# Gate phase reworked so that the sigmoid, the embedding product and the new residual stream are formed in the PSUM banks, with its semaphores recounted

A Trainium2 kernel in raw Bass, reviewed for correctness before it was run.

## The reference

~~~python
import math
import jax, jax.numpy as jnp
from jax import lax
import numpy as np
D_MODEL = 1024
BATCH = 1
SEQ = 512
DEPTH = 2
CHUNK = 64
N_MIXERS = 2
N_A = (DEPTH + 1) // 2
N_B = DEPTH // 2
N_HEADS_A = 16
HEAD_DIM_A = D_MODEL // N_HEADS_A
Q_BLOCK = 128
D_RNN = D_MODEL
N_BLOCKS_B = 8
BLOCK_B = D_RNN // N_BLOCKS_B
CONV_B = 4
LRU_C = 8.0
D_FF = 2816
CONV_F = 3
D_PLE = 256
LN_EPS = 1e-5
ALPHA = (2.0 * DEPTH) ** 0.25
BETA = (8.0 * DEPTH) ** -0.25
kernel_name = "fox_rglru_deepnorm_convffn_hybrid"
def layer_norm(x, g, b):
    xf = x.astype(jnp.float32)
    mu = jnp.mean(xf, axis=-1, keepdims=True)
    xc = xf - mu
    var = jnp.mean(xc * xc, axis=-1, keepdims=True)
    y = xc * lax.rsqrt(var + LN_EPS) * g.astype(jnp.float32) + b.astype(jnp.float32)
    return y.astype(x.dtype)
def causal_dwconv(x, w, b):
    k, c = w.shape
    y = lax.conv_general_dilated(
        x, w[:, None, :].astype(x.dtype), window_strides=(1,), padding=[(k - 1, 0)],
        dimension_numbers=("NWC", "WIO", "NWC"), feature_group_count=c)
    return y + b.astype(x.dtype)
def forgetting_attention(x, w_in, b_f, w_out):
    bsz, s, _ = x.shape
    h, dh = N_HEADS_A, HEAD_DIM_A
    proj = x @ w_in
    q, k, v, fg = jnp.split(proj, [D_MODEL, 2 * D_MODEL, 3 * D_MODEL], axis=-1)
    q = q.reshape(bsz, s, h, dh).transpose(0, 2, 1, 3)
    k = k.reshape(bsz, s, h, dh).transpose(0, 2, 1, 3)
    v = v.reshape(bsz, s, h, dh).transpose(0, 2, 1, 3)
    log_f = jax.nn.log_sigmoid((fg + b_f).astype(jnp.float32))
    c = jnp.cumsum(log_f, axis=1).transpose(0, 2, 1)
    n_blk = s // Q_BLOCK
    qb = q.reshape(bsz, h, n_blk, Q_BLOCK, dh).transpose(2, 0, 1, 3, 4)
    cb = c.reshape(bsz, h, n_blk, Q_BLOCK).transpose(2, 0, 1, 3)
    pos_k = jnp.arange(s)
    scale = 1.0 / math.sqrt(dh)
    def one_block(args):
        q_i, c_i, i = args
        logits = jnp.einsum("bhqd,bhkd->bhqk", q_i, k).astype(jnp.float32) * scale
        logits = logits + c_i[..., None] - c[:, :, None, :]
        pos_q = i * Q_BLOCK + jnp.arange(Q_BLOCK)
        mask = pos_k[None, :] <= pos_q[:, None]
        logits = jnp.where(mask, logits, -jnp.inf)
        probs = jax.nn.softmax(logits, axis=-1)
        return jnp.einsum("bhqk,bhkd->bhqd", probs.astype(v.dtype), v)
    o = lax.map(one_block, (qb, cb, jnp.arange(n_blk)))
    o = o.transpose(1, 0, 3, 2, 4).reshape(bsz, s, D_MODEL)
    return o @ w_out
def rglru_block(x, w_in, conv_w, conv_b, w_a, b_a, w_i, b_i, lam, w_out):
    bsz, s, _ = x.shape
    proj = x @ w_in
    xb, gb = jnp.split(proj, [D_RNN], axis=-1)
    xb = causal_dwconv(xb, conv_w, conv_b)
    xh = xb.reshape(bsz, s, N_BLOCKS_B, BLOCK_B)
    r = jax.nn.sigmoid(jnp.einsum("bsnc,ncd->bsnd", xh, w_a) + b_a).reshape(bsz, s, D_RNN)
    ig = jax.nn.sigmoid(jnp.einsum("bsnc,ncd->bsnd", xh, w_i) + b_i).reshape(bsz, s, D_RNN)
    log_a = -LRU_C * r.astype(jnp.float32) * jax.nn.softplus(-lam.astype(jnp.float32))
    a = jnp.exp(log_a)
    mult = jnp.sqrt(-jnp.expm1(2.0 * log_a))
    u = mult * (ig * xb).astype(jnp.float32)
    def combine(left, right):
        a1, b1 = left
        a2, b2 = right
        return a1 * a2, a2 * b1 + b2
    _, hseq = lax.associative_scan(combine, (a, u), axis=1)
    y = hseq.astype(x.dtype) * jax.nn.gelu(gb)
    return y @ w_out
def conv_ffn(x, w_up, conv_w, conv_b, w_down):
    hdn = x @ w_up
    hdn = causal_dwconv(hdn, conv_w, conv_b)
    val, gate = jnp.split(hdn, [D_FF], axis=-1)
    return (jax.nn.gelu(gate) * val) @ w_down
def setup_inputs(seed: int = 0) -> dict:
    key = jax.random.key(seed)
    ks = jax.random.split(key, 32)
    f32 = jnp.float32
    nrm = lambda k, shape, sc: jax.random.normal(k, shape, f32) * sc
    x = nrm(ks[0], (BATCH, SEQ, D_MODEL), 1.0)
    p = nrm(ks[1], (DEPTH, BATCH, SEQ, D_PLE), 1.0)
    col_scale = jnp.concatenate([
        jnp.ones((2 * D_MODEL,), f32),
        jnp.full((D_MODEL,), BETA, f32),
        jnp.full((N_HEADS_A,), 0.1, f32)])
    a_w_in = nrm(ks[2], (N_A, D_MODEL, 3 * D_MODEL + N_HEADS_A), D_MODEL ** -0.5) * col_scale
    a_b_f = jnp.linspace(1.0, 6.0, N_HEADS_A, dtype=f32)[None, :] + nrm(ks[3], (N_A, N_HEADS_A), 0.1)
    a_w_out = nrm(ks[4], (N_A, D_MODEL, D_MODEL), D_MODEL ** -0.5 * BETA)
    b_w_in = nrm(ks[5], (N_B, D_MODEL, 2 * D_RNN), D_MODEL ** -0.5)
    b_conv_w = nrm(ks[6], (N_B, CONV_B, D_RNN), CONV_B ** -0.5)
    b_conv_b = nrm(ks[7], (N_B, D_RNN), 0.02)
    b_w_a = nrm(ks[8], (N_B, N_BLOCKS_B, BLOCK_B, BLOCK_B), BLOCK_B ** -0.5)
    b_b_a = nrm(ks[9], (N_B, N_BLOCKS_B, BLOCK_B), 0.02)
    b_w_i = nrm(ks[10], (N_B, N_BLOCKS_B, BLOCK_B, BLOCK_B), BLOCK_B ** -0.5)
    b_b_i = nrm(ks[11], (N_B, N_BLOCKS_B, BLOCK_B), 0.02)
    a_pow_c = jax.random.uniform(ks[12], (N_B, D_RNN), f32, 0.9, 0.999)
    a_base = a_pow_c ** (1.0 / LRU_C)
    b_lam = jnp.log(a_base) - jnp.log1p(-a_base)
    b_w_out = nrm(ks[13], (N_B, D_RNN, D_MODEL), D_RNN ** -0.5 * BETA)
    f_w_up = nrm(ks[14], (DEPTH, D_MODEL, 2 * D_FF), D_MODEL ** -0.5)
    f_conv_w = nrm(ks[15], (DEPTH, CONV_F, 2 * D_FF), CONV_F ** -0.5)
    f_conv_b = nrm(ks[16], (DEPTH, 2 * D_FF), 0.02)
    f_w_down = nrm(ks[17], (DEPTH, D_FF, D_MODEL), D_FF ** -0.5 * BETA)
    ln1_g = 1.0 + nrm(ks[18], (DEPTH, D_MODEL), 0.02)
    ln1_b = nrm(ks[19], (DEPTH, D_MODEL), 0.02)
    ln2_g = 1.0 + nrm(ks[20], (DEPTH, D_MODEL), 0.02)
    ln2_b = nrm(ks[21], (DEPTH, D_MODEL), 0.02)
    ple_w = nrm(ks[22], (DEPTH, D_PLE, D_MODEL), D_PLE ** -0.5 * BETA)
    ple_gate_w = nrm(ks[23], (DEPTH, D_MODEL, D_MODEL), D_MODEL ** -0.5)
    ple_gate_b = nrm(ks[24], (DEPTH, D_MODEL), 0.02)
    return {"x": x, "p": p,
            "a_w_in": a_w_in, "a_b_f": a_b_f, "a_w_out": a_w_out,
            "b_w_in": b_w_in, "b_conv_w": b_conv_w, "b_conv_b": b_conv_b,
            "b_w_a": b_w_a, "b_b_a": b_b_a, "b_w_i": b_w_i, "b_b_i": b_b_i,
            "b_lam": b_lam, "b_w_out": b_w_out,
            "f_w_up": f_w_up, "f_conv_w": f_conv_w, "f_conv_b": f_conv_b, "f_w_down": f_w_down,
            "ln1_g": ln1_g, "ln1_b": ln1_b, "ln2_g": ln2_g, "ln2_b": ln2_b,
            "ple_w": ple_w, "ple_gate_w": ple_gate_w, "ple_gate_b": ple_gate_b}
def reference(x, p, a_w_in, a_b_f, a_w_out,
              b_w_in, b_conv_w, b_conv_b, b_w_a, b_b_a, b_w_i, b_b_i, b_lam, b_w_out,
              f_w_up, f_conv_w, f_conv_b, f_w_down,
              ln1_g, ln1_b, ln2_g, ln2_b,
              ple_w, ple_gate_w, ple_gate_b):
    for i in range(DEPTH):
        j = i // N_MIXERS
        if i % N_MIXERS == 0:
            m = forgetting_attention(x, a_w_in[j], a_b_f[j], a_w_out[j])
        else:
            m = rglru_block(x, b_w_in[j], b_conv_w[j], b_conv_b[j], b_w_a[j], b_b_a[j],
                            b_w_i[j], b_b_i[j], b_lam[j], b_w_out[j])
        x = layer_norm(ALPHA * x + m, ln1_g[i], ln1_b[i])
        ff = conv_ffn(x, f_w_up[i], f_conv_w[i], f_conv_b[i], f_w_down[i])
        x = layer_norm(ALPHA * x + ff, ln2_g[i], ln2_b[i])
        gate = jax.nn.sigmoid(x @ ple_gate_w[i] + ple_gate_b[i])
        x = x + gate * (p[i] @ ple_w[i])
    return x
_drawn_inputs = setup_inputs
def setup_inputs(seed=0):
    import zlib
    import numpy as np
    out = dict(_drawn_inputs(seed))
    spreads = {}
    factors = {'b_conv_b': 2.724, 'b_b_a': 64.0, 'b_b_i': 52.981, 'f_conv_b': 6.27, 'ple_gate_b': 8.0}
    for name, (base, spread) in spreads.items():
        noise = np.random.default_rng([zlib.crc32(name.encode()), seed]).standard_normal(out[name].shape)
        drawn = base * np.exp(spread * noise) if base else spread * noise
        out[name] = __import__('jax').numpy.asarray(drawn.astype(out[name].dtype))
    for name, factor in factors.items():
        out[name] = (out[name] * factor).astype(out[name].dtype)
    return out
~~~

## The kernel before

This version passed the check below.

Parts that the change does not touch are left out, as marked.

~~~python
from contextlib import ExitStack
import concourse.bass as bass
from concourse import mybir
F32 = mybir.dt.float32
F32R = mybir.dt.float32r
BF16 = mybir.dt.bfloat16
ALU = mybir.AluOpType
ACT = mybir.ActivationFunctionType
AX_X = mybir.AxisListType.X
P = 128
SEQ = 512
D_MODEL = 1024
DEPTH = 2
HEADS = 16
HEAD_DIM = D_MODEL // HEADS
D_FF = 2816
D_PLE = 256
CONV_F = 3
CONV_B = 4
LN_EPS = 1e-5
ALPHA = (2.0 * DEPTH) ** 0.25
KT = D_MODEL // P
FT = D_FF // P
PAIRS = HEADS // 2
PLE_TILES = D_PLE // P
QT = SEQ // P
UNIT = KT * P
OUT_TOGETHER = 5
SHIFT_TILES = 3
SLOTS = 4
TURN_AT = 2
FIRST_AT = (1, 1, 4, 5, 6)
SECOND_AT = (0, 1, 3, 4, 5)
GATES_AT = (1, 4)
PARTS_AT = 4
PLE_AT = (1, 3)
EMB_READ = (0, 3, 5, 6, 7, 8, 8, 8, 8, 8)
MASKED = -3.0e38
LOG1P_TERMS = [1.0 / (2 * n + 1) for n in range(9)]
COLS = {}
# ... lines 41 to 51 left out
N_COLS = _columns()
# ... lines 53 to 87 left out
def hybrid_trunk_kernel(nc, xT, pT, w_square, w_down, w_forget, b_forget, w_lru, columns, outT):
    phases = plan()
    with ExitStack() as ctx:
        def sem(name):
            return ctx.enter_context(nc.semaphore(name))
        start = (nc.sbuf_base + 63) // 64 * 64
        size = 207 * 1024
        ctx.enter_context(nc.sbuf_tensor("arena", [P, size // 4], F32))
# ... lines 96 to 174 left out
        a = [next_at]
        next_hi = place("next_hi", [P, KT, SEQ], F32R, a)
        next_lo = place("next_lo", [P, KT, SEQ], F32R, a)
        banks = [ctx.enter_context(nc.psum_tensor(f"bank{n}", [P, SEQ], F32)) for n in range(8)]
        c_dram = nc.dram_tensor("forget_rows", (HEADS, 2, SEQ), F32, kind="Internal").ap()
# ... lines 180 to 184 left out
        consts_set = sem("consts_set")
        x_hi_ready, x_lo_ready = sem("x_hi_ready"), sem("x_lo_ready")
        mix_hi_ready, mix_lo_ready = sem("mix_hi_ready"), sem("mix_lo_ready")
        fg_done, fg_chan, fg_turned, fg_abs, fg_exp, fg_steps, fg_summed, fg_rows = (
            sem(n) for n in ("fg_done", "fg_chan", "fg_turned", "fg_abs", "fg_exp", "fg_steps", "fg_summed",
                             "fg_rows"))
        fg_stored, row_loaded = sem("fg_stored"), sem("row_loaded")
        q_read, q_ready, kv_read, k_ready = sem("q_read"), sem("q_ready"), sem("kv_read"), sem("k_ready")
        vt_done, vt_read = sem("vt_done"), sem("vt_read")
        s_done, max_ready, exp_ready, probs_ready = (sem("s_done"), sem("max_ready"), sem("exp_ready"),
                                                     sem("probs_ready"))
        pt_done, pt_read, pv_done = sem("pt_done"), sem("pt_read"), sem("pv_done")
        o_read = sem("o_read")
        tile_read = {n: sem(f"{n}_read") for n in phases if n not in ("qkv", "rg")}
        part_sum, shift_done, shift_ready, parts_ready, sum_ready, mean_done, var_done, var_ready = (
            sem(n) for n in ("part_sum", "shift_done", "shift_ready", "parts_ready", "sum_ready", "mean_done",
                             "var_done", "var_ready"))
        dev_ready, diag_ready, spread_done, scaled = (
            sem(n) for n in ("dev_ready", "diag_ready", "spread_done", "scaled"))
        dist_ready, square_done = sem("dist_ready"), sem("square_done")
        conv_first, conv_done, gelu_done, h_ready, h_hi_ready, h_lo_ready = (
            sem(n) for n in ("conv_first", "conv_done", "gelu_done", "h_ready", "h_hi_ready", "h_lo_ready"))
        p_loaded, p_hi_ready, p_lo_ready, gated, emb_added = (
            sem(n) for n in ("p_loaded", "p_hi_ready", "p_lo_ready", "gated", "emb_added"))
        lru_w_loaded = [sem(f"lru_w_loaded{n}") for n in range(2)]
        lam_exp, lam_abs = sem("lam_exp"), sem("lam_abs")
        rg_first, rg_conv, rg_gates, rg_sig, rg_sqrt, rg_gelu, rg_y = (
            sem(n) for n in ("rg_first", "rg_conv", "rg_gates", "rg_sig", "rg_sqrt", "rg_gelu", "rg_y"))
        rg_x_read, rg_g_read, emb_done = sem("rg_x_read"), sem("rg_g_read"), sem("emb_done")
        stored = sem("stored")
        block = ctx.enter_context(nc.Block())
        def unit_start(widths, r):
            return sum(widths[:r % 3])
        def one(t, m):
            return t[:, m, :] if isinstance(m, int) else t[:, bass.ds(m, 1), :].rearrange("p a n -> p (a n)")
        def next_tiles(r):
            return ((), (0,), (1,), (2, 3))[r]
        @block.sync
        def _(sp):
            for n in range(KT // 4):
                sp.dma_start(x[:, 2 * n:2 * n + 2, :], xT[:, 2 * n:2 * n + 2, :]).then_inc(x_loaded[n], 16)
            square_first = [0]
            for name, ph in phases.items():
                base = square_first[0]
                n = len(ph.slots)
                with sp.Fori(0, ph.iters) as i:
                    for r, s in enumerate(ph.slots):
                        sp.wait_ge(unit_split, ph.slot_free(i, r))
                        w = ph.widths[r]
                        if name.startswith("down"):
                            c = unit_start(ph.widths, r)
                            src = w_down[bass.ds(i * (n // 3) + (int(name[-1]) * KT + r // 3), 1), :, c:c + w]
                        else:
                            src = w_square[bass.ds(i * n + (base + r), 1), :, :]
                        sp.dma_start(stage[:, s, 0:w],
                                     src.rearrange("a p n -> (a p) n")).then_inc(unit_loaded[s], 16)
                    if name == "rg":
                        for half in range(2):
                            sp.wait_ge(rg_gates, i * 2 + (half + 1))
                            sp.dma_start(w_ai[:, half, :], w_lru[bass.ds(i * 2 + half, 1), :, :]
                                         .rearrange("a p n -> (a p) n")).then_inc(lru_w_loaded[half], 16)
                if not name.startswith("down"):
                    square_first[0] += ph.iters * n
            for m in range(KT):
                sp.wait_ge(emb_added, 4 + KT + m + 1)
                sp.dma_start(outT[m], x[:, m, :]).then_inc(stored, 16)
            sp.wait_ge(stored, 16 * KT)
        @block.gpsimd
        def _(pool):
            pool.sem_inc(unit_split, SLOTS)
            pool.memset(waiter[:], 0.0)
            pool.memset(shift_of[:], 1.0 / (SHIFT_TILES * P))
            pool.memset(mean_of[:], 1.0 / D_MODEL)
            pool.memset(less_shift[:], -1.0 / P)
            pool.memset(ident[:], 1.0)
            pool.memset(ident_bf[:], 1.0)
            pool.memset(mask_bf[:], 0.0)
            pool.memset(up_to[:], 1.0)
            pool.drain()
            pool.memset(q_a[HEAD_DIM:HEAD_DIM + 2, :, :].bitcast(F32), 1.0)
            pool.drain()
            for m in (ident, ident_bf):
                pool.affine_select(out=m[:], in_=m[:], compare_op=ALU.is_equal, fill=0.0, base=0,
                                   pattern=[[-1, P]], channel_multiplier=1)
            pool.affine_select(out=up_to[:, 0:P], in_=up_to[:, 0:P], compare_op=ALU.is_ge, fill=0.0, base=0,
                               pattern=[[1, P]], channel_multiplier=-1)
            pool.affine_select(out=mask_bf[:], in_=mask_bf[:], compare_op=ALU.is_ge, fill=MASKED, base=0,
                               pattern=[[-1, P]], channel_multiplier=1)
            pool.drain()
            pool.sem_inc(consts_set, 1)
            for ph in phases.values():
                with pool.Fori(0, ph.iters) as i:
                    for r, s in enumerate(ph.slots):
                        w = ph.widths[r]
                        pool.wait_ge(unit_loaded[s], ph.fills(i, r) * 16)
                        pool.wait_ge(unit_used, ph.slot_free(i, r))
                        pool.tensor_tensor(waiter[:], waiter[:], waiter[:], ALU.mult)
                        pool.drain()
                        pool.tensor_scalar(w_hi[:, s, 0:w], stage[:, s, 0:w], 1.0, 0.0, ALU.mult, ALU.add)
                        pool.drain()
                        pool.tensor_tensor(w_lo[:, s, 0:w], stage[:, s, 0:w], w_hi[:, s, 0:w].bitcast(F32),
                                           ALU.subtract).then_inc(unit_split, 1)
        @block.tensor
        def _(pe):
            pe.sem_inc(unit_used, SLOTS)
            def unit_ready(ph, i, r):
                pe.wait_ge(unit_split, ph.done(i, r))
            def three(out, s, c, m_hi, m_lo, first, last):
                pe.matmul(out, w_hi[:, s, c:c + P], m_hi, start=first, stop=False)
                pe.matmul(out, w_hi[:, s, c:c + P], m_lo, start=False, stop=False)
                return pe.matmul(out, w_lo[:, s, c:c + P], m_hi, start=False, stop=last)
            def whole_tile(ph, i, r, bank, hi, lo, beside={}):
                unit_ready(ph, i, r)
# ... lines 298 to 305 left out
            def token_sums(c, src, weights, start, stop):
                for t in range(QT):
                    mm = pe.matmul(banks[6][:, c + t:c + t + 1], src[:, t * P:(t + 1) * P], weights,
                                   start=start and t == 0, stop=stop, skip_group_check=True)
                return mm
            def norm_parts(n, step):
                if step == 0:
# ... lines 313 to 352 left out
            S_AT = [(3, 384), (4, 0), (3, 0), (2, 0)]
# ... lines 354 to 371 left out
            PT_AT = [(5, 0), (6, 0), (5, 0), (5, 256)]
# ... lines 373 to 400 left out
            def head(j, h, at):
# ... lines 402 to 407 left out
                return {k: (lambda todo=todo: [step() for step in todo]) for k, todo in beside.items()}
            pe.wait_ge(x_lo_ready, KT)
            project(0, 0, 0, {1: turn_forget})
            project(0, 1, 1, {3: sum_forget})
# ... lines 412 to 421 left out
            EARLY_OUT = [(k, r) for r in range(3) for k in range(KT - 1)]
# ... lines 423 to 438 left out
            def square_phase(name, hi, lo, hi_ready, lo_ready, count, together, wide, between=None,
# ... lines 440 to 446 left out
                for k, r, part in steps:
                    if (k, r) in started:
                        continue
                    if k == 0 and part == high:
                        unit_ready(ph, 0, r)
                        pe.wait_ge(tile_read[name], r + 1)
                        if bank_free is not None:
                            bank_free(r)
                    if (k, part) not in waited:
                        waited.add((k, part))
                        pe.wait_ge(hi_ready if part == high else lo_ready, count + k + 1)
                    s, c = ph.slots[r], k * P
                    if part == high:
# ... lines 460 to 467 left out
                with pe.Fori(1, ph.iters) as i:
                    for r in range(4):
                        pe.wait_ge(tile_read[name], i * 4 + (r + 1))
                        whole_tile(ph, i, r, r, hi, lo, beside_last if r == 3 else {})
            def down_tile(name, layer, i, half, beside={}):
                ph = phases[name]
                pe.wait_ge(tile_read[name], i * 2 + (half + 1))
                k = 0
                for part in range(3):
# ... lines 477 to 491 left out
            def ple_tiles(name, layer, a, b):
                ph = phases[name]
                for m in range(a, b):
# ... lines 495 to 498 left out
                    if m >= 4:
                        pe.wait_ge(tile_read[name], m - 3)
                    for k in range(PLE_TILES):
                        mm = three(banks[2 + m % 4][:], ph.slots[r], (c * 2 + k) * P, p_hi[:, k, :], p_lo[:, k, :],
# ... lines 503 to 507 left out
                if b == KT:
                    pe.wait_ge(tile_read[name], KT - 2)
            def rest_of_layer(layer):
                square_phase(f"out{layer}", mix_hi, mix_lo, mix_hi_ready, mix_lo_ready, layer * KT,
# ... lines 512 to 516 left out
                square_phase(f"up{layer}", x_hi, x_lo, x_hi_ready, x_lo_ready, (layer * 3 + 1) * KT, KT, 3)
                pe.wait_ge(tile_read[f"up{layer}"], 4 + 2 * FT - 2)
                down_rounds(f"down{layer}", layer, 0, KT // 4)
                norm_shift(2 * layer + 1)
# ... lines 521 to 543 left out
            def rg_round(i, first):
                for r in range(4):
                    if first:
                        pe.wait_ge(tile_read["gate0"], 4 + KT - 3 + r)
                    if r == 0 and first:
                        pe.wait_ge(x_lo_ready, 3 * KT + 1)
                    pe.wait_ge((rg_x_read, rg_g_read)[r // 2], i * 2 + (r % 2 + 1))
                    beside = {}
                    if first and r == 0:
                        beside = {k: (lambda k=k: pe.wait_ge(x_lo_ready, 3 * KT + k + 2)) for k in range(KT - 1)}
                    if r == 2:
                        beside = {GATES_AT[half]: (lambda half=half: rg_gate_products(i, half)) for half in range(2)}
# ... lines 556 to 561 left out
        def _(dve):
# ... lines 563 to 578 left out
            def norm_tile(n, m):
                xm = x[:, m, :]
                dve.tensor_tensor(dist[:, m % 2, :], xm, shift[:], ALU.subtract).then_inc(dist_ready, 1)
            def layer_norm(n, layer, g):
                def center(m):
# ... lines 584 to 592 left out
                dve.tensor_tensor(norm_stat[:, QT:2 * QT], banks[6][:, QT:2 * QT], norm_stat[:, 0:QT],
                                  ALU.subtract).then_inc(var_ready, 1)
                dve.wait_ge(dev_ready, n + 1)
                dve.reciprocal(norm_stat[:, 0:QT], norm_stat[:, QT:2 * QT])
# ... lines 597 to 604 left out
                for m in range(KT + 1):
# ... lines 606 to 609 left out
                    if m > 0:
                        dve.wait_ge(x_hi_ready, (x_round[0] * KT) + m)
                        dve.tensor_tensor(x_lo[:, m - 1, :], x[:, m - 1, :], x_hi[:, m - 1, :].bitcast(F32),
                                          ALU.subtract).then_inc(x_lo_ready, 1)
                    if m + 4 < KT:
                        center(m + 4)
# ... lines 616 to 618 left out
            def residual_phase(name, n, per_round, units):
                ph = phases[name]
                def residual(i, r, add_from, add_to):
# ... lines 622 to 624 left out
                    dve.scalar_tensor_tensor(xm, xm, ALPHA, banks[r][:], ALU.mult,
                                             ALU.add).then_inc(tile_read[name], 1)
                    dve.drain()
                    if add_from is not None:
# ... lines 629 to 655 left out
            for m in range(KT):
                dve.wait_ge(x_hi_ready, m + 1)
                dve.tensor_tensor(x_lo[:, m, :], x[:, m, :], x_hi[:, m, :].bitcast(F32),
                                  ALU.subtract).then_inc(x_lo_ready, 1)
            x_round[0] = 1
            dve.wait_ge(fg_done, 1)
            dve.tensor_scalar(z_chan[:], banks[5][0:HEADS, :], bf[:, 0:1], None, ALU.add).then_inc(fg_chan, 1)
            z, e, r0, r1, acc, minus_log = (fg[:, n, :] for n in range(6))
            dve.wait_ge(fg_turned, 1)
# ... lines 665 to 670 left out
            dve.drain()
            dve.scalar_tensor_tensor(minus_log, acc, 2.0, z, ALU.mult, ALU.add).then_inc(fg_steps, 1)
            lz, le, l0, l1, l2 = (lam4[:, n, :] for n in range(5))
            c = COLS["rg_lam"]
# ... lines 675 to 718 left out
            def mixed(j):
                dve.wait_ge(mix_hi_ready, j + 1)
                lo = mix_lo[:, bass.ds(j, 1), :].rearrange("p a n -> p (a n)")
                hi = mix_hi[:, bass.ds(j, 1), :].rearrange("p a n -> p (a n)")
                dve.tensor_tensor(lo, banks[7][:], hi.bitcast(F32), ALU.subtract)
                dve.drain()
                dve.sem_inc(mix_lo_ready, 1)
# ... lines 726 to 731 left out
            dve.tensor_tensor(c_rows[:, 1, :], banks[7][0:HEADS, :], c_rows[:, 0, :].bitcast(F32),
                              ALU.subtract).then_inc(fg_rows, 1)
            keys_low(0)
            dve.wait_ge(lam_exp, 1)
            log1p_twice(l0, le, l1, l1, l2)
            dve.tensor_scalar(lz, lz, 0.0, 4.0, ALU.max, ALU.mult)
            dve.drain()
            dve.scalar_tensor_tensor(lam4[:, 5, :], l2, 8.0, lz, ALU.mult, ALU.add)
            dve.drain()
            dve.tensor_scalar(lz, lam4[:, 5, :], -2.0, None, ALU.mult).then_inc(lam_abs, 1)
# ... lines 742 to 755 left out
            def conv_ffn(layer):
                name = f"up{layer}"
                base = COLS["conv", layer]
                with dve.Fori(0, FT // 2) as i:
                    for half in range(2):
                        for part in (1, 0):
                            r = half * 2 + part
                            c = (i * 4 + r) * (CONV_F + 1) + base
                            t = tmp[:, r, :]
                            dve.wait_ge(conv_first, layer * 2 * FT + i * 4 + (half * 2 + (2 - part)))
                            dve.scalar_tensor_tensor(t[:, 1:SEQ], banks[r][:, 0:SEQ - 1], cols[:, bass.ds(c + 1, 1)],
                                                     t[:, 1:SEQ], ALU.mult, ALU.add)
                            dve.drain()
                            dve.scalar_tensor_tensor(t[:, 2:SEQ], banks[r][:, 0:SEQ - 2], cols[:, bass.ds(c, 1)],
                                                     t[:, 2:SEQ], ALU.mult, ALU.add).then_inc(conv_done, 1)
                            dve.wait_ge(conv_done, layer * 2 * FT + i * 4 + (half * 2 + (2 - part)))
                        dve.sem_inc(tile_read[name], 2)
                        n = layer * FT + i * 2 + (half + 1)
                        dve.wait_ge(gelu_done, n)
                        dve.tensor_tensor(tmp[:, half * 2, :], tmp[:, half * 2, :], tmp[:, half * 2 + 1, :],
                                          ALU.mult).then_inc(h_ready, 1)
                        dve.wait_ge(h_hi_ready, n)
                        lo = h_lo[:, bass.ds(i * 2 + half, 1), :].rearrange("p a n -> p (a n)")
                        hi = h_hi[:, bass.ds(i * 2 + half, 1), :].rearrange("p a n -> p (a n)")
                        dve.tensor_tensor(lo, tmp[:, half * 2, :], hi.bitcast(F32), ALU.subtract)\
                            .then_inc(h_lo_ready, 1)
            def embed(layer):
                for k in range(PLE_TILES):
                    dve.wait_ge(p_hi_ready, layer * 2 + k + 1)
                    dve.tensor_tensor(p_lo[:, k, :], p_in[:, k, :], p_hi[:, k, :].bitcast(F32),
                                      ALU.subtract).then_inc(p_lo_ready, 1)
            def gate(layer):
                last = layer == DEPTH - 1
                with dve.Fori(0, 2) as i:
                    for r in range(4):
                        m = i * 4 + r
                        xm = x[:, bass.ds(m, 1), :].rearrange("p a n -> p (a n)")
                        dve.wait_ge(gated, i * 4 + (layer * KT + r + 1))
                        dve.tensor_tensor(tmp[:, r, :], tmp[:, r, :],
                                          emb[:, bass.ds(m, 1), :].rearrange("p a n -> p (a n)"), ALU.mult)
                        dve.drain()
                        dve.tensor_tensor(xm, xm, tmp[:, r, :], ALU.add).then_inc(emb_added, 1)
                        dve.drain()
                        if not last:
                            for m in next_tiles(r):
                                dve.wait_ge(x_hi_ready, i * 4 + (x_round[0] * KT + m + 1))
                                dve.tensor_tensor(one(next_lo, i * 4 + m), one(x, i * 4 + m),
                                                  one(next_hi, i * 4 + m).bitcast(F32),
                                                  ALU.subtract).then_inc(x_lo_ready, 1)
                x_round[0] += not last
            def rest_of_layer(layer):
                residual_phase(f"out{layer}", 2 * layer, 4, 1)
                dve.sem_inc(tile_read[f"up{layer}"], 4)
                layer_norm(2 * layer, layer, "ln1_g")
                dve.sem_inc(tile_read[f"down{layer}"], 2)
                conv_ffn(layer)
                embed(layer)
                residual_phase(f"down{layer}", 2 * layer + 1, 2, 3)
                layer_norm(2 * layer + 1, layer, "ln2_g")
                gate(layer)
            dve.sem_inc(h_lo_ready, 2)
            dve.sem_inc(rg_x_read, 2)
            dve.sem_inc(emb_added, 4)
            for layer in range(DEPTH):
                dve.sem_inc(tile_read[f"out{layer}"], 4)
            rest_of_layer(0)
            def rg_convolve(i, half):
                c = (i * 2 + half) * (CONV_B + 1) + COLS["rg_conv"]
                dve.wait_ge(rg_first, i * 2 + (half + 1))
                for lag in range(1, CONV_B):
                    dve.scalar_tensor_tensor(conv_x[:, half, lag:SEQ], banks[half][:, 0:SEQ - lag],
                                             cols[:, bass.ds(c + (CONV_B - 1 - lag), 1)],
                                             conv_x[:, half, lag:SEQ], ALU.mult, ALU.add)
                    dve.drain()
                dve.sem_inc(rg_x_read, 1)
                dve.sem_inc(rg_conv, 1)
            def rg_input(i, half):
                dve.wait_ge(rg_sig, i * 2 + (half + 3))
                dve.tensor_tensor(gate_i[:, half, :], gate_i[:, half, :], conv_x[:, half, :], ALU.mult)
            def rg_scan(i, half):
                dve.wait_ge(rg_sqrt, i * 2 + (half + 1))
                dve.scalar_tensor_tensor(drive[:], decay[:, half, :], 1.0, half_t[:, half, :], ALU.add, ALU.mult)
                dve.drain()
                dve.tensor_tensor(drive[:], drive[:], gate_i[:, half, :], ALU.mult)
                dve.drain()
                dve.tensor_tensor_scan(state[:, half, :], decay[:, half, :], drive[:], 0.0, ALU.mult, ALU.add)
                dve.drain()
            def rg_output(i, half):
                dve.wait_ge(rg_gelu, i * 2 + (half + 1))
                dve.tensor_tensor(state[:, half, :], state[:, half, :], gelu_g[:, half, :],
                                  ALU.mult).then_inc(rg_y, 1)
            def rg_low(i, half):
                dve.wait_ge(mix_hi_ready, i * 2 + (half + 1 + KT))
                m = i * 2 + half
                dve.tensor_tensor(one(mix_lo, m), state[:, half, :], one(mix_hi, m).bitcast(F32),
                                  ALU.subtract).then_inc(mix_lo_ready, 1)
            with dve.Fori(0, KT // 2) as i:
                for step in (rg_convolve, rg_input, rg_scan, rg_output, rg_low):
# ... lines 854 to 857 left out
        def _(act):
            def norm_squares(n):
                act.wait_ge(shift_done, n + 1)
                act.copy(shift[:], banks[6][:]).then_inc(shift_ready, 1)
                for m in range(KT):
                    act.wait_ge(dist_ready, n * KT + m + 1)
                    act.activation(dist[:, m % 2, :], dist[:, m % 2, :], ACT.Square).then_inc(square_done, 1)
            def layer_norm(n, layer, b, beside=None):
                act.wait_ge(var_ready, n + 1)
                act.activation(norm_stat[:, QT:2 * QT], norm_stat[:, QT:2 * QT], ACT.Sqrt,
                               bias=LN_EPS).then_inc(dev_ready, 1)
                if beside is not None:
                    beside(-1)
                for m in range(KT):
# ... lines 872 to 874 left out
                    act.activation(x[:, m, :], x[:, m, :], ACT.Identity,
                                   bias=cols[:, c:c + 1]).then_inc(x_hi_ready, 1)
                    if beside is not None:
                        beside(m)
            act.dma_start(wf[:], w_forget).then_inc(fg_w_loaded, 16)
# ... lines 880 to 883 left out
            for m in range(KT):
                if m % 2 == 0:
                    act.wait_ge(x_loaded[m // 2], 16)
                act.copy(x_hi[:, m, :], x[:, m, :]).then_inc(x_hi_ready, 1)
            act.wait_ge(fg_abs, 1)
            act.activation(fg[:, 1, :], fg[:, 1, :], ACT.Exp, scale=-1.0).then_inc(fg_exp, 1)
# ... lines 890 to 895 left out
            def keys(j, scored):
# ... lines 897 to 902 left out
                for to in (k_a, k_b):
                    for h in range(2):
                        act.copy(to[0:HEAD_DIM, h, :], banks[1][h * HEAD_DIM:(h + 1) * HEAD_DIM, :])
                act.drain()
                act.sem_inc(kv_read, 1)
            def values(j, turned):
                act.wait_ge(unit_used, phases["qkv"].done(j, 2))
                if turned:
                    act.wait_ge(vt_done, j)
                act.copy(v_chan[:], banks[0][:]).then_inc(kv_read, 1)
            def token_values(j):
                act.wait_ge(vt_done, j + 1)
                act.copy(v_tok[:].rearrange("p t c -> p (t c)"), banks[7][:]).then_inc(vt_read, 1)
            def exponentials(j, h, weighed):
                if weighed:
                    act.wait_ge(pt_done, j * 6 - (3 - h * 3))
                for n, (t, (bank, c)) in enumerate(((3, (2, 0)), (2, (3, 0)), (0, (3, 384)), (1, (4, 0)))):
                    act.wait_ge(max_ready, j * 8 + (h * 4 + max(n + 1, 3 if n in (1, 2) else 0)))
                    a0, w = t * (t + 1) // 2 * P, (t + 1) * P
                    act.activation(probs[:, h, a0:a0 + w], banks[bank][:, c:c + w], ACT.Exp,
# ... lines 923 to 925 left out
            def turned_probs(j, h, weighed):
                for step, (bank, a0, w) in enumerate(((5, 0, 512), (6, 512, 384), (5, 896, 384))):
                    act.wait_ge(pt_done, j * 6 + (h * 3 + step + 1))
                    if step == 0 and weighed:
                        act.wait_ge(pv_done, j * 2 + h)
                    act.copy(probs_t[:, a0:a0 + w], banks[bank][:, 0:w]).then_inc(pt_read, 1)
            def outputs(j):
                act.wait_ge(pv_done, j * 2 + 2)
                act.copy(mix_hi[:, bass.ds(j, 1), :].rearrange("p a n -> p (a n)"), banks[7][:])\
                    .then_inc(mix_hi_ready, 1)
            def attend(j, j_next, project_it, first):
                exponentials(j, 0, not first)
                token_values(j)
                exponentials(j, 1, not first)
                turned_probs(j, 0, not first)
                if project_it:
                    keys(j_next, True)
# ... lines 943 to 954 left out
            def conv_ffn(layer):
                name = f"up{layer}"
                base = COLS["conv", layer]
                with act.Fori(0, FT // 2) as i:
                    for half in range(2):
                        act.wait_ge(unit_used, phases[name].done(i, half * 2 + 1))
                        act.wait_ge(h_lo_ready, i * 2 + (layer * FT + half + 1))
                        for part in (1, 0):
                            r = half * 2 + part
                            c = (i * 4 + r) * (CONV_F + 1) + base
                            act.activation(tmp[:, r, :], banks[r][:], ACT.Identity, bias=cols[:, bass.ds(c + 3, 1)],
                                           scale=cols[:, bass.ds(c + 2, 1)]).then_inc(conv_first, 1)
                        act.wait_ge(conv_done, i * 4 + (layer * 2 * FT + half * 2 + 1))
                        act.activation(tmp[:, half * 2 + 1, :], tmp[:, half * 2 + 1, :],
                                       ACT.Gelu_apprx_tanh).then_inc(gelu_done, 1)
                        act.wait_ge(h_ready, i * 2 + (layer * FT + half + 1))
                        act.copy(h_hi[:, bass.ds(i * 2 + half, 1), :].rearrange("p a n -> p (a n)"),
                                 tmp[:, half * 2, :]).then_inc(h_hi_ready, 1)
            def embedding_input(layer):
                act.wait_ge(unit_used, phases[f"up{layer}"].done(2 * FT // 4 - 1, 3))
                act.wait_ge(h_lo_ready, layer * FT + 2 + FT)
                act.dma_start(p_in[:], pT[layer]).then_inc(p_loaded, 16)
                act.wait_ge(p_loaded, 16 * (layer + 1))
                for k in range(PLE_TILES):
                    act.copy(p_hi[:, k, :], p_in[:, k, :]).then_inc(p_hi_ready, 1)
            def embedding(layer, a, b):
                for m in range(a, b):
                    act.wait_ge(emb_done, layer * KT + m + 1)
                    act.copy(emb[:, m, :], banks[2 + m % 4][:]).then_inc(tile_read[f"ple{layer}"], 1)
            def gate(layer):
                name = f"gate{layer}"
                with act.Fori(0, 2) as i:
                    for r in range(4):
                        act.wait_ge(unit_used, phases[name].done(i, r))
                        act.wait_ge(emb_added, i * 4 + (layer * KT + r + 1))
                        act.activation(tmp[:, r, :], banks[r][:], ACT.Sigmoid,
                                       bias=cols[:, bass.ds(i * 4 + (COLS["gate_b", layer] + r), 1)])\
                            .then_inc(gated, 1)
                        act.drain()
                        act.sem_inc(tile_read[name], 1)
                        if layer < DEPTH - 1:
                            for m in next_tiles(r):
                                act.wait_ge(emb_added, i * 4 + (4 + layer * KT + m + 1))
                                act.copy(one(next_hi, i * 4 + m), one(x, i * 4 + m)).then_inc(x_hi_ready, 1)
            def rest_of_layer(layer):
                norm_squares(2 * layer)
                layer_norm(2 * layer, layer, "ln1_b")
                conv_ffn(layer)
                embedding_input(layer)
                norm_squares(2 * layer + 1)
                act.sem_inc(tile_read[f"gate{layer}"], 4)
                layer_norm(2 * layer + 1, layer, "ln2_b",
                           lambda m: embedding(layer, EMB_READ[m + 1], EMB_READ[m + 2]))
                gate(layer)
            act.sem_inc(rg_sig, 2)
            act.sem_inc(rg_g_read, 2)
            rest_of_layer(0)
            act.wait_ge(lam_abs, 2)
            rg = phases["rg"]
            def col(c):
                return cols[:, c:c + 1] if isinstance(c, int) else cols[:, bass.ds(c, 1)]
            def rg_blocks(i, reused):
                if reused:
                    act.wait_ge(rg_y, i * 2)
                for half in range(2):
                    c = (i * 2 + half) * (CONV_B + 1) + COLS["rg_conv"]
                    act.wait_ge(unit_used, rg.done(i, half))
                    act.activation(conv_x[:, half, :], banks[half][:], ACT.Identity, bias=col(c + CONV_B),
                                   scale=col(c + (CONV_B - 1))).then_inc(rg_first, 1)
                for half in range(2):
                    m = i * 2 + half
                    act.wait_ge(rg_gates, m + 3)
                    act.activation(gate_r[:, half, :], banks[4 + half * 2][:], ACT.Sigmoid,
                                   bias=col(m + COLS["rg_ba"]))
                    act.activation(gate_i[:, half, :], banks[5 + half * 2][:], ACT.Sigmoid,
                                   bias=col(m + COLS["rg_bi"]))
                    act.drain()
                    act.sem_inc(rg_sig, 1)
                for half in range(2):
                    at = bass.ds(i * 2 + half, 1) if not isinstance(i, int) else slice(half, half + 1)
                    act.activation(decay[:, half, :], gate_r[:, half, :], ACT.Exp, scale=lam4[:, 0, at])
                    act.activation(half_t[:, half, :], gate_r[:, half, :], ACT.Tanh, scale=lam4[:, 5, at])
# ... lines 1037 to 1044 left out
                for half in range(2):
                    act.wait_ge(rg_y, i * 2 + (half + 1))
                    act.copy(one(mix_hi, i * 2 + half), state[:, half, :]).then_inc(mix_hi_ready, 1)
            rg_blocks(0, False)
            with act.Fori(1, rg.iters) as i:
                rg_blocks(i, True)
            rest_of_layer(1)
def _tiles(w):
    k, n = w.shape[0] // P, w.shape[1] // P
    return w.reshape(k, P, n, P).transpose(2, 1, 0, 3).reshape(n, P, k * P)
def _per_channel(v):
    return v.reshape(-1, P).T
def kernel(**inputs):
    import numpy as np
# ... lines 1059 to 1064 left out
    def rest(layer):
# ... lines 1066 to 1068 left out
        out += [np.concatenate([ple[4 * n + c] for c in range(4)], axis=1) for n in range(2)]
        return out + list(_tiles(g["ple_gate_w"][layer]))
    square += rest(0)
    rg = _tiles(g["b_w_in"][0])
# ... lines 1073 to 1097 left out
    ins = [nc.dram_tensor(n, a.shape, F32, kind="ExternalInput").ap() for n, a in arrays.items()]
    out = nc.dram_tensor("outT", (KT, P, SEQ), F32, kind="ExternalOutput").ap()
# ... lines 1100 to 1103 left out
~~~

## The change

The gate at the end of each layer stops using the SBUF buffer `tmp`. ScalarE takes the sigmoid in place in the gate's PSUM bank, and VectorE multiplies it by the embedding and adds `x` there. In layer 0, ScalarE then reads the bank for `next_hi`, VectorE for `next_lo`, and ScalarE last copies it to `x` and frees the bank. In the last layer VectorE writes `x` directly and frees the bank itself, so `emb_added` needs no starting credit.

~~~diff
--- before.py
+++ after.py
@@ -216,10 +216,8 @@
         def unit_start(widths, r):
             return sum(widths[:r % 3])
         def one(t, m):
             return t[:, m, :] if isinstance(m, int) else t[:, bass.ds(m, 1), :].rearrange("p a n -> p (a n)")
-        def next_tiles(r):
-            return ((), (0,), (1,), (2, 3))[r]
         @block.sync
         def _(sp):
             for n in range(KT // 4):
                 sp.dma_start(x[:, 2 * n:2 * n + 2, :], xT[:, 2 * n:2 * n + 2, :]).then_inc(x_loaded[n], 16)
@@ -245,9 +243,9 @@
                                          .rearrange("a p n -> (a p) n")).then_inc(lru_w_loaded[half], 16)
                 if not name.startswith("down"):
                     square_first[0] += ph.iters * n
             for m in range(KT):
-                sp.wait_ge(emb_added, 4 + KT + m + 1)
+                sp.wait_ge(emb_added, KT + m + 1)
                 sp.dma_start(outT[m], x[:, m, :]).then_inc(stored, 16)
             sp.wait_ge(stored, 16 * KT)
         @block.gpsimd
         def _(pool):
@@ -784,25 +782,27 @@
                     dve.wait_ge(p_hi_ready, layer * 2 + k + 1)
                     dve.tensor_tensor(p_lo[:, k, :], p_in[:, k, :], p_hi[:, k, :].bitcast(F32),
                                       ALU.subtract).then_inc(p_lo_ready, 1)
             def gate(layer):
+                name = f"gate{layer}"
                 last = layer == DEPTH - 1
                 with dve.Fori(0, 2) as i:
                     for r in range(4):
                         m = i * 4 + r
                         xm = x[:, bass.ds(m, 1), :].rearrange("p a n -> p (a n)")
+                        gate_bank = banks[r][:]
                         dve.wait_ge(gated, i * 4 + (layer * KT + r + 1))
-                        dve.tensor_tensor(tmp[:, r, :], tmp[:, r, :],
+                        dve.tensor_tensor(gate_bank, gate_bank,
                                           emb[:, bass.ds(m, 1), :].rearrange("p a n -> p (a n)"), ALU.mult)
                         dve.drain()
-                        dve.tensor_tensor(xm, xm, tmp[:, r, :], ALU.add).then_inc(emb_added, 1)
+                        dve.tensor_tensor(xm if last else gate_bank, gate_bank, xm, ALU.add).then_inc(emb_added, 1)
+                        if not last:
+                            dve.wait_ge(x_hi_ready, i * 4 + (x_round[0] * KT + r + 1))
+                            dve.tensor_tensor(one(next_lo, m), gate_bank, one(next_hi, m).bitcast(F32),
+                                              ALU.subtract).then_inc(x_lo_ready, 1)
                         dve.drain()
-                        if not last:
-                            for m in next_tiles(r):
-                                dve.wait_ge(x_hi_ready, i * 4 + (x_round[0] * KT + m + 1))
-                                dve.tensor_tensor(one(next_lo, i * 4 + m), one(x, i * 4 + m),
-                                                  one(next_hi, i * 4 + m).bitcast(F32),
-                                                  ALU.subtract).then_inc(x_lo_ready, 1)
+                        if last:
+                            dve.sem_inc(tile_read[name], 1)
                 x_round[0] += not last
             def rest_of_layer(layer):
                 residual_phase(f"out{layer}", 2 * layer, 4, 1)
                 dve.sem_inc(tile_read[f"up{layer}"], 4)
@@ -814,9 +814,8 @@
                 layer_norm(2 * layer + 1, layer, "ln2_g")
                 gate(layer)
             dve.sem_inc(h_lo_ready, 2)
             dve.sem_inc(rg_x_read, 2)
-            dve.sem_inc(emb_added, 4)
             for layer in range(DEPTH):
                 dve.sem_inc(tile_read[f"out{layer}"], 4)
             rest_of_layer(0)
             def rg_convolve(i, half):
@@ -985,18 +984,16 @@
                 name = f"gate{layer}"
                 with act.Fori(0, 2) as i:
                     for r in range(4):
                         act.wait_ge(unit_used, phases[name].done(i, r))
-                        act.wait_ge(emb_added, i * 4 + (layer * KT + r + 1))
-                        act.activation(tmp[:, r, :], banks[r][:], ACT.Sigmoid,
+                        act.activation(banks[r][:], banks[r][:], ACT.Sigmoid,
                                        bias=cols[:, bass.ds(i * 4 + (COLS["gate_b", layer] + r), 1)])\
                             .then_inc(gated, 1)
-                        act.drain()
-                        act.sem_inc(tile_read[name], 1)
                         if layer < DEPTH - 1:
-                            for m in next_tiles(r):
-                                act.wait_ge(emb_added, i * 4 + (4 + layer * KT + m + 1))
-                                act.copy(one(next_hi, i * 4 + m), one(x, i * 4 + m)).then_inc(x_hi_ready, 1)
+                            act.wait_ge(emb_added, i * 4 + (layer * KT + r + 1))
+                            act.copy(one(next_hi, i * 4 + r), banks[r][:]).then_inc(x_hi_ready, 1)
+                            act.wait_ge(x_lo_ready, i * 4 + (3 * KT + r + 1))
+                            act.copy(one(x, i * 4 + r), banks[r][:]).then_inc(tile_read[name], 1)
             def rest_of_layer(layer):
                 norm_squares(2 * layer)
                 layer_norm(2 * layer, layer, "ln1_b")
                 conv_ffn(layer)
~~~

## The check

The check is the build for the chip, then a run in the instruction-level simulator with its race detector on. The run must end, and the outputs must be finite and agree with the reference within bounds. The ways it can end:

A. it passes
B. a data race: two accesses to the same memory (SBUF, PSUM or DRAM) that nothing orders, a PSUM bank conflict among them
C. a semaphore race: a wait that different increments can meet, or an increment or clear that is not ordered with a wait and can change what the wait sees
D. deadlock or hang: instructions wait on each other for ever, whether the build finds the cycle, the simulator stops, or the run times out
E. NaN or inf turns up in an output or on the way
F. wrong values: finite, but they differ from the reference by more than the check allows
G. a read of memory that was never written or still holds another tile's data, or an access out of bounds
H. the build refuses the kernel: no space, an operand or instruction that the hardware rules do not allow, or a check of the builder such as low-precision accumulation
I. the chip stops the program with an error

## The review, before the run

**Gate banks 0 to 3, layer 0.** The accesses to one bank form a single chain.
- PE's last matmul leads to ScalarE through `unit_used`.
- The in-place Sigmoid leads to VectorE through `gated`. The product, a `drain` and the sum follow.
- The sum leads to ScalarE through `emb_added`, for the `next_hi` copy.
- That copy leads to VectorE through `x_hi_ready`, for the `next_lo` subtract.
- The subtract leads to ScalarE through `x_lo_ready`, for the `x` copy, which increments `tile_read[name]` for PE.

No two engines hold one bank at once. This matters because the Trainium skill's PSUM page makes even two overlapping reads from different engines a collision. ScalarE starts tile r+1 only after its last read of bank r.

**Gate banks, layer 1.** ScalarE may run ahead, but only onto another bank. VectorE drains before `dve.sem_inc(tile_read[name], 1)`, so PE's second write to the bank follows the product and the sum.

**Counts.**
- `emb_added` has 8 increments per layer and no credit. Layer 0 waits for 1 to 8. The store waits `KT + m + 1`, which is 9 to 16, and only layer 1 can reach that.
- `x_lo_ready` holds 8 + 8 + 8 = 24 before gate 0. ScalarE waits for 25 to 32, matching `3 * KT + r + 1`.
- `x_hi_ready` is also 24 with `x_round[0]` at 3, so VectorE waits for 25 to 32.
- `gated` is unchanged, at 1 to 8 and 9 to 16.
- `tile_read["gate0"]` is 4 + 8 = 12. Trip 1 waits for 5 to 8. `rg_round` waits `4 + KT - 3 + r`, which is 9 to 12 and is exactly the second release of bank r.

**Deadlock.** For each tile, ScalarE's copy needs the sum, the subtract needs that copy, and the last copy needs the subtract. The engines' program orders agree with this. PE's second trip needs only first-trip work. The first `rg_round` waits for `x_lo_ready` up to 32, after PE has already issued every gate matmul.

**`x` is now written by ScalarE in layer 0.** VectorE's read of the same tile is ordered by `emb_added`. The next use, in `residual_phase("out1")`, comes after PE has waited for `tile_read["gate0"]` up to 12 and then signalled the out phase. The last-layer store waits on the VectorE sum that writes `x`.

**`next_hi` and `next_lo`.** PE waits on `x_lo_ready`, which follows the ScalarE copy and the VectorE subtract of the same tile. They are written slightly earlier than before, but within the same phase. `tmp` is no longer live there, so no new overlay conflict appears.

**`emb`.** ScalarE finished these copies during the norm, before its Sigmoids. The order to VectorE through `gated` is unchanged.

**Operand rules.** Each VectorE instruction has one PSUM input and one SBUF input, inside the PSUM page's limit of one. All PSUM writes are fp32. By the same page, engine writes leave the written-bits alone. A `three` group opens with `start=first` and covers the whole [128, 512] bank, so engine-written data cannot leak into a sum.

**Numerics.** The arithmetic is the same in fp32. `next_hi` is rounded from the same value as `x`, and `x` is a plain fp32 copy.

**Least trust: `tile_read["gate1"]`.** It now has two incrementing engines: `act.sem_inc(..., 4)` and then VectorE's eight. PE's first-round waits are 1 to 4, and the fourth may come while VectorE makes 5. The credit of 4 precedes ScalarE's Sigmoid, which precedes `gated`, which precedes every VectorE increment. The increments are therefore totally ordered, and a wait for 4 or less depends only on the credit. The waits for 5 to 8 need VectorE's releases in bank order.

A smaller doubt is a use of `emb_added` or `next_tiles` in the omitted lines. Every visible use has been changed consistently.

Chances: A 84%, B 4%, C 5%, D 3%, E 0.5%, F 1.5%, G 0.5%, H 1%, I 0.5%.

Forecast: A

## The result

The version passed the check. It also gave the right result on a Trainium2 chip.

## An earlier try

An earlier version of this change failed with a data race:

~~~text
PsumBankConflict: PSUM bank conflict (core 0): DVE READ(bank0) and the earlier Activation READ(bank0) both use PSUM bank 0, partitions 0-31, and nothing orders them: the earlier instruction is Activation instruction #346 and engine DVE is only synchronized with Activation instructions through #345. Two engines may not access one 2048-byte PSUM bank within the same 32-partition quadrant at the same time, reads included and whether or not their bytes overlap (here partitions 0-127 on Activation and 0-127 on DVE): the bank is one single-ported RAM per partition and the hardware does not arbitrate. On trn2 the NEFF runs to completion and NRT reports TRAINIUM_NC_ERROR_TYPE_PSUM_COLLISION (NRT_EXEC_COMPLETED_WITH_ERR, code 1004), a colliding read can return corrupted data and a colliding Activation or DVE write is mostly dropped; measured for every pairing of a PE write, an Activation read or write and a DVE read or write in one block, clean across quadrants and across banks. Order the two with a semaphore wait, or put them on different banks. (neuron-cc's scheduler fences such pairs, in a pass concourse does not run; Tile serializes the accesses to each PSUM bank.)
[cut]
~~~

From that version to this one:

~~~diff
--- before.py
+++ after.py
@@ -198,20 +198,20 @@
         tile_read = {n: sem(f"{n}_read") for n in phases if n not in ("qkv", "rg")}
         part_sum, shift_done, shift_ready, parts_ready, sum_ready, mean_done, var_done, var_ready = (
             sem(n) for n in ("part_sum", "shift_done", "shift_ready", "parts_ready", "sum_ready", "mean_done",
                              "var_done", "var_ready"))
         dev_ready, diag_ready, spread_done, scaled = (
             sem(n) for n in ("dev_ready", "diag_ready", "spread_done", "scaled"))
         dist_ready, square_done = sem("dist_ready"), sem("square_done")
         conv_first, conv_done, gelu_done, h_ready, h_hi_ready, h_lo_ready = (
             sem(n) for n in ("conv_first", "conv_done", "gelu_done", "h_ready", "h_hi_ready", "h_lo_ready"))
-        p_loaded, p_hi_ready, p_lo_ready, gated, emb_added, x_kept = (
-            sem(n) for n in ("p_loaded", "p_hi_ready", "p_lo_ready", "gated", "emb_added", "x_kept"))
+        p_loaded, p_hi_ready, p_lo_ready, gated, emb_added = (
+            sem(n) for n in ("p_loaded", "p_hi_ready", "p_lo_ready", "gated", "emb_added"))
         lru_w_loaded = [sem(f"lru_w_loaded{n}") for n in range(2)]
         lam_exp, lam_abs = sem("lam_exp"), sem("lam_abs")
         rg_first, rg_conv, rg_gates, rg_sig, rg_sqrt, rg_gelu, rg_y = (
             sem(n) for n in ("rg_first", "rg_conv", "rg_gates", "rg_sig", "rg_sqrt", "rg_gelu", "rg_y"))
         rg_x_read, rg_g_read, emb_done = sem("rg_x_read"), sem("rg_g_read"), sem("emb_done")
         stored = sem("stored")
         block = ctx.enter_context(nc.Block())
         def unit_start(widths, r):
             return sum(widths[:r % 3])
@@ -793,21 +793,21 @@
                         dve.wait_ge(gated, i * 4 + (layer * KT + r + 1))
                         dve.tensor_tensor(gate_bank, gate_bank,
                                           emb[:, bass.ds(m, 1), :].rearrange("p a n -> p (a n)"), ALU.mult)
                         dve.drain()
                         dve.tensor_tensor(xm if last else gate_bank, gate_bank, xm, ALU.add).then_inc(emb_added, 1)
                         if not last:
                             dve.wait_ge(x_hi_ready, i * 4 + (x_round[0] * KT + r + 1))
                             dve.tensor_tensor(one(next_lo, m), gate_bank, one(next_hi, m).bitcast(F32),
                                               ALU.subtract).then_inc(x_lo_ready, 1)
-                            dve.wait_ge(x_kept, i * 4 + (r + 1))
                         dve.drain()
-                        dve.sem_inc(tile_read[name], 1)
+                        if last:
+                            dve.sem_inc(tile_read[name], 1)
                 x_round[0] += not last
             def rest_of_layer(layer):
                 residual_phase(f"out{layer}", 2 * layer, 4, 1)
                 dve.sem_inc(tile_read[f"up{layer}"], 4)
                 layer_norm(2 * layer, layer, "ln1_g")
                 dve.sem_inc(tile_read[f"down{layer}"], 2)
                 conv_ffn(layer)
                 embed(layer)
                 residual_phase(f"down{layer}", 2 * layer + 1, 2, 3)
@@ -985,19 +985,20 @@
                 with act.Fori(0, 2) as i:
                     for r in range(4):
                         act.wait_ge(unit_used, phases[name].done(i, r))
                         act.activation(banks[r][:], banks[r][:], ACT.Sigmoid,
                                        bias=cols[:, bass.ds(i * 4 + (COLS["gate_b", layer] + r), 1)])\
                             .then_inc(gated, 1)
                         if layer < DEPTH - 1:
                             act.wait_ge(emb_added, i * 4 + (layer * KT + r + 1))
                             act.copy(one(next_hi, i * 4 + r), banks[r][:]).then_inc(x_hi_ready, 1)
-                            act.copy(one(x, i * 4 + r), banks[r][:]).then_inc(x_kept, 1)
+                            act.wait_ge(x_lo_ready, i * 4 + (3 * KT + r + 1))
+                            act.copy(one(x, i * 4 + r), banks[r][:]).then_inc(tile_read[name], 1)
             def rest_of_layer(layer):
                 norm_squares(2 * layer)
                 layer_norm(2 * layer, layer, "ln1_b")
                 conv_ffn(layer)
                 embedding_input(layer)
                 norm_squares(2 * layer + 1)
                 act.sem_inc(tile_read[f"gate{layer}"], 4)
                 layer_norm(2 * layer + 1, layer, "ln2_b",
                            lambda m: embedding(layer, EMB_READ[m + 1], EMB_READ[m + 2]))
~~~

## Which parts matter

Each of these was run through the same check:

- the change without its part at lines 249 to 249 (from `sp.wait_ge(emb_added, 4 + KT + m + 1)`) of the kernel before: deadlocked ("DeadlockException: Deadlock detected! / simulate(): machine quiescent with 5 timeline(s) still parked — deadlock: /   core 0 I-644: parked on SemWait { wait: SyncWait { sync_type: semaphore, id: 175, ant_name: Some("emb_added"), wait_mode: sem_ge_imm, wait_value: Some(17), wait_reg: None }, receive_overhead_ns: 0 }")

## Why

The version passes because each gate bank has only one user at a time, and because the waits on `emb_added` were lowered together with the removed credit. One earlier try and one partial run show what happens when either point is missing.

**Bank order in layer 0.** After PE hands the bank to ScalarE, it passes between ScalarE and VectorE four times.
- The in-place Sigmoid increments `gated`, and VectorE waits for it before the product and the sum.
- The sum increments `emb_added`, and ScalarE waits for it before the `next_hi` copy.
- That copy increments `x_hi_ready`, and VectorE waits for it before the `next_lo` subtract.
- The subtract increments `x_lo_ready`. ScalarE waits at `act.wait_ge(x_lo_ready, i * 4 + (3 * KT + r + 1))` before the copy into `x`.

The last step is the one the earlier try lacked. There, the copy into `x` directly followed the `next_hi` copy and had no wait. VectorE's `x_hi_ready` wait covered the first copy only, so the subtract and the second copy could read one bank together. The simulator reported two reads of bank 0, with VectorE synchronised through Activation #345 and not #346. That fits these two copies. Both accesses being reads did not excuse them.

**Release of the bank in layer 0.** The copy into `x` is now the last access, so it carries `.then_inc(tile_read[name], 1)`. The earlier try had VectorE release the bank after a wait on `x_kept`. Keeping a VectorE release without that wait would let PE overwrite a bank that ScalarE still had to read (not run). The same increment also orders the write of `x`: `rg_round` waits for `tile_read["gate0"]` at 9 to 12, and the total is 4 + 8 = 12.

**The number in the `x_lo_ready` wait.** Three rounds of eight come first: the initial split and two norms. Gate 0 therefore produces 25 to 32, as `3 * KT + r + 1` asks. `rg_round` uses the same base, `3 * KT + 1`. A base one round too low would be met before the subtract and reopen the bank race (not run).

**No circle between ScalarE and VectorE.** In ScalarE's code, the `next_hi` copy with its increment stands before the `x_lo_ready` wait. In VectorE's code, the sum with its increment stands before the `x_hi_ready` wait. Each engine gives before it waits.

**`emb_added` without its credit.** The old code added 4 at the start because ScalarE waited for `tmp` to be free. Now the only increments are VectorE's sums, two layers of eight, 16 in all. The store waits for `KT + m + 1`, which is 9 to 16.

The run that kept `4 + KT + m + 1` shows the opposite. Its store loop, the last part of the sync engine's code, asks for 13, 14, 15 and 16 at m = 0 to 3 and for 17 at m = 4. VectorE's sixteen sums are then spent and no code raises the semaphore further. The message names exactly `wait_value: Some(17)`. The reverse slip, keeping the credit with the new waits, would let the wait before the store of tile 0 be met by layer 0's fifth sum, so that it no longer guards layer 1's result (not run).

**Layer 1.** VectorE alone ends the use of the bank. It drains and then does `dve.sem_inc(tile_read[name], 1)`. ScalarE's credit of 4 on `tile_read["gate1"]` precedes its Sigmoids, hence `gated`, hence all of VectorE's increments.

**What is not settled.** No other part of the change was removed alone, so the roles of the layer 1 release and the drains rest on reading. The five parked timelines of the partial run are named only in part. `next_hi` and `next_lo` are placed at `next_at`, which is set in omitted lines; only the passing runs speak for their earlier writes.

## On a chip

This version also gave the right result on a Trainium2 chip, so little stays open here beyond how often that was repeated, which nothing shown tells. In general, the Trainium skill's page "PSUM — Partial Sum Buffer" says colliding reads can return wrong data near the edge of the overlap even without the error. A chip run without that error is therefore weaker evidence of bank order than the detector's pass together with the waits in the code.

## The review in hindsight

The forecast was right. The deciding step was the chain for layer 0, above all "The subtract leads to ScalarE through `x_lo_ready`, for the `x` copy". It went with the remark that two overlapping reads from different engines also collide. That is exactly the edge whose absence failed the earlier try.

The count on `emb_added` was also worked out with real numbers: eight increments per layer, no credit, store waits of 9 to 16. The partial run confirms it from the other side, since it stopped at 17.

One flaw is small. The line "`tmp` is no longer live there, so no new overlay conflict appears" draws a conclusion about `next_hi` and `next_lo` from the retirement of a different buffer. Their earlier writes needed a comparison with whatever shares their space, or should have been listed as open. The `Least trust` place, two incrementing engines on `tile_read["gate1"]`, was closed by a sound order argument.

## What to carry to other kernels

When an intermediate result stays in a PSUM bank and two engines both read it, order the reads too, and check that each semaphore covers the last access by that engine and not an earlier one. Let the engine that touches the bank last carry the increment that releases it. When a starting credit on a semaphore is removed, recount every wait on it, those on other engines included: one store wait left four too high was enough to deadlock the kernel.
